# A change to a kernel

A Trainium2 kernel in raw Bass. Each change is traced through the code before it is run; then its result is given, and at the end why.

## The inputs

From the reference program:

~~~python
D_MODEL = 1024
BATCH = 1
SEQ = 256
DEPTH = 2
HEAD_DIM = 64
ROPE_THETA = 10000.0
A_Q_HEADS = 8
A_KV_HEADS = 2
A_WINDOW = 128
A_BLOCK = 128
B_Q_HEADS = 8
B_Q_RANK = 256
B_IDX_HEADS = 8
B_IDX_DIM = HEAD_DIM
B_TOPK_MAX = 256
B_QBLOCK = 128
C_HEADS = 16
C_BLOCK = 256
C_TOPK = 3
C_QCHUNK = 16
D_FF = 4 * D_MODEL
N_EVEN = (DEPTH + 1) // 2
N_ODD = DEPTH // 2
DN_ALPHA = (2 * DEPTH) ** 0.25
DN_BETA = (8 * DEPTH) ** -0.25
LN_EPS = 1e-5
RMS_EPS = 1e-6
AB_WIDTHS = (A_Q_HEADS * HEAD_DIM, A_KV_HEADS * HEAD_DIM, A_KV_HEADS * HEAD_DIM,
             B_Q_RANK, HEAD_DIM, HEAD_DIM, B_IDX_DIM, B_IDX_HEADS)
AB_IN_WIDTH = sum(AB_WIDTHS)
AB_MIX_WIDTH = (A_Q_HEADS + B_Q_HEADS) * HEAD_DIM
C_WIDTH = C_HEADS * HEAD_DIM
N_A_LAYERS = DEPTH // 2
N_B_LAYERS = DEPTH - N_A_LAYERS
HGRN_EXPAND = 128
HGRN_HEADS = D_MODEL // HGRN_EXPAND
HGRN_DK = HGRN_EXPAND
HGRN_DV = D_MODEL // HGRN_HEADS
HGRN_CHUNK = 64
MLA_HEADS = 16
MLA_NOPE = 128
MLA_ROPE = 64
MLA_V = 128
def setup_inputs(seed=0):
    out = dict(first_inputs(seed))
    for name, value in second_inputs(seed + 1).items():
        if name != "x":
            out[name + "_2"] = value
    return out
def setup_inputs(seed=0):
    import zlib
    import numpy as np
    out = dict(_drawn_inputs(seed))
    spreads = {}
    factors = {'ab_q_norm': 8.0,
     'ab_sinks': 6.295,
     'hgrn_norm_2': 3.351,
     'hgrn_g_norm_2': 4.693,
     'mla_norm_2': 8.0,
     'mla_q_norm_2': 8.0,
     'kv_in_norm_2': 8.0,
     'kv_norm_2': 8.0,
     'final_norm_2': 8.807,
     'mlp_norm_2': 4.258}
    for name, (base, spread) in spreads.items():
        noise = np.random.default_rng([zlib.crc32(name.encode()), seed]).standard_normal(out[name].shape)
        drawn = base * np.exp(spread * noise) if base else spread * noise
        out[name] = __import__('jax').numpy.asarray(drawn.astype(out[name].dtype))
    for name, factor in factors.items():
        out[name] = (out[name] * factor).astype(out[name].dtype)
    return out
~~~

## The kernel

This version passes the check below. Parts that the changes do not touch are left out, as marked.

~~~python
import math
import concourse.bass as bass
from concourse import mybir
from contextlib import ExitStack
D = 1024
SEQ = 256
P = 128
TT = SEQ // P
KT = D // P
HD = 64
D_FF = 4 * D
HEADS_A, KV_A, HEADS_B, HEADS_C = 8, 2, 8, 16
# ... lines 13 to 18 left out
LN_EPS, RMS_EPS = 1e-5, 1e-6
# ... lines 20 to 22 left out
SLOTS = 4
AB = 0
M0 = AB + 11
CU = M0 + 32
M1 = CU + 16
HG = M1 + 32
M2 = HG + 20
ML = M2 + 32
M3 = ML + 18
UNITS = M3 + 32
PAIRS = D_FF // 256
COL = {}
# ... lines 35 to 37 left out
    COL[_name] = _at
# ... lines 39 to 62 left out
def two_block_kernel(nc, stream, ada_w, ada_b, x, x_t, pos, cols, ln_g, ln_b, sinks, g_norm, final_norm,
# ... lines 64 to 69 left out
    with ctx:
# ... lines 71 to 74 left out
        raw = sb("raw", [P, SLOTS, UNIT])
# ... lines 76 to 78 left out
        hT = sb("hT", [P, 2, KT, SEQ], f32r)
        hT_hi, hT_lo = hT[:, 0], hT[:, 1]
        R = sb("R", [P, 2, KT, SEQ], f32r)
        A = sb("A", [P, ARENA])
        ident = sb("ident", [P, P])
        perm = sb("perm", [P, P])
        ones = sb("ones", [P, P])
# ... lines 86 to 92 left out
        zero8 = sb("zero8", [P, KT])
# ... lines 94 to 101 left out
        ve = sb("ve", [P, 16])
        nw = sb("nw", [P, 1, 16])
        ss = sb("ss", [P, TT, 2])
        nmr = sb("nmr", [P, TT])
        rstd = sb("rstd", [P, 16])
        sink_n = lb_c[:, 0, :]
        mx, nb, sm, sk, ri = (sb(x_, [P, 4, 2]) for x_ in ("mx", "nb", "sm", "sk", "ri"))
        banks = ctx.enter_context(nc.psum_tensor("banks", [P, 8, 512], f32))
        B = [banks[:, i, :] for i in range(8)]
# ... lines 111 to 119 left out
        def two(v):
            return v.rearrange("p (a b) -> p a b", a=2)
        hTf = arena(HTF, KT, SEQ)
# ... lines 123 to 141 left out
        N = arena(SCR, TT, D)
        rows = arena(SCR + 2048, 2, D)
        u_f = arena(SCR + 4096, 2, 512)
        R_hi, R_lo = R[:, 0], R[:, 1]
        u_hi = [R[:, 0, 2 * i:2 * i + 2, :] for i in range(2)]
        u_lo = [R[:, 1, 2 * i:2 * i + 2, :] for i in range(2)]
# ... lines 148 to 152 left out
        TURNED = HTF + 1536
# ... lines 154 to 156 left out
        C_V, C_QK = SCR, SCR + 2048
        C_TMP = C_QK + 4096
        H_Q, H_K, H_F, H_V, H_G, H_ST = 0, 2048, 4096, 6144, 8192, 10240
        H_S01 = H_ST + 2048
        H_TMP = H_S01 + 1024
# ... lines 162 to 170 stand in the diff
        band_b = A[:, BAND_MASK:BAND_MASK + 192].bitcast(bf16)
# ... lines 172 to 178 left out
        raw_full = [sem(f"raw_full{i}") for i in range(SLOTS)]
        ld_start = [sem(f"ld_start{i}") for i in range(KT)]
        (hi_done, lo_done, unit_done, fill_done, fill_read, u_ready, v_step, y_done, y_read, rstd_ready,
         n_ready, pair_turned, pair_f, pair_ready, x_ready) = map(sem, (
# ... lines 183 to 188 stand in the diff
        ld_adas = [sem(f"ld_ada{i}") for i in range(3)]
        ld_rows = [[sem(f"ld_row_w{i}{j}") for j in range(2)] for i in range(2)]
        silu_ready, row_ready = sem("silu_ready"), sem("row_ready")
        var_ready, root_out, half_set = sem("var_ready"), sem("root_out"), sem("half_set")
# ... lines 193 to 236 left out
        def fills(u, form, src, reader, dsts):
            return [("fill", u, i, len(dsts), form, src, reader, d) for i, d in enumerate(dsts)]
# ... lines 239 to 243 left out
        def rest(u):
            return [("rest", u)]
        def downs(u0, groups, after=None, tiles=range(TT)):
# ... lines 247 to 258 left out
            rope = lambda tile: [("rope", AB_TMP, TURNED, AB_QK + 256 * tile, 512)]
# ... lines 260 to 300 left out
                s += (exps(c) if c >= 0 else []) + fills(u, "T", "h", "rope", [C_TMP]) + rest(u - 1 + SLOTS)
# ... lines 302 to 311 left out
        def hg_steps():
# ... lines 313 to 330 left out
            s += [("first_tile", HG + 16, 0), ("first_tile", HG + 17, 1), ("turn_tile", 1)]
# ... lines 332 to 353 stand in the diff
            for n in range(MLA_HEADS + LAG):
# ... lines 355 to 362 stand in the diff
            return s + downs(ML + 10, list(range(8)), {0: turn_pair("lb", 0) + turn_pair("lb", 1),
                                                       1: turn_pair("lb", 2) + turn_pair("lb", 3)})
# ... lines 365 to 370 stand in the diff
        STEPS += [("finish", 1)] + bound(0, "ln", AB + 10, mod) + [
            ("rows", 0, 1), ("mlp", 0, M0, 2, 1)]
        STEPS += [("finish", 2)] + bound(1, "ln", M0 + 31, mod, lead=(CU, CU + 1)) + [("gate", 2)] + c_steps()
        STEPS += [("finish", 3)] + bound(2, "ln", CU + 15, mod) + [
# ... lines 375 to 381 stand in the diff
        SWAPPED = range(10, 15)
# ... lines 383 to 386 left out
        def D_unit(u0, k):
            return u0 + (2 * k + 2 if k < PAIRS - 1 else 2 * PAIRS - 1)
        LOOPS = (PAIRS - 4) // 2
# ... lines 390 to 397 stand in the diff
                if k == 4:
# ... lines 399 to 417 left out
            def loads(first, last):
                with sp.Fori(first, last) as i:
                    for s in range(SLOTS):
                        sp.wait_ge(lo_done, SLOTS * i + (s + 1 - SLOTS))
                        load(SLOTS * i + s, s)
# ... lines 423 to 430 left out
            for u in range(SLOTS * first, SLOTS * last):
                if 8 + u - (CU + 12) in SWAPPED:
# ... lines 433 to 439 stand in the diff
            for t in range(TT):
                sp.wait_ge(out_ready, t + 1)
                sp.dma_start(out[t * P:(t + 1) * P, :], N[:, t, :]).then_inc(stored, 16)
            sp.wait_ge(stored, 16 * TT)
        @block.tensor
        def _(pe):
# ... lines 446 to 453 left out
            def weights(u):
                pe.wait_ge(lo_done, u + 1)
            def mm3(o, lh, ll, rh, rl, start, stop):
                pe.matmul(o, lh, rh, start=start, stop=False, skip_group_check=True)
                pe.matmul(o, lh, rl, start=False, stop=False, skip_group_check=True)
                return pe.matmul(o, ll, rh, start=False, stop=stop, skip_group_check=True)
# ... lines 460 to 463 left out
            def fill(u, part, parts, form, src, reader):
# ... lines 465 to 469 left out
                if u not in led:
# ... lines 471 to 477 stand in the diff
                        t, h = part // 2, part % 2
# ... lines 479 to 482 left out
                    else:
                        for a in range(1 if form == "Th" else 2):
                            o = bank[:, 256 * a:256 * a + 256]
# ... lines 486 to 493 stand in the diff
                                               wl[:, k, 0:256], k == 0, k == kts - 1)
# ... lines 495 to 498 left out
                    last.then_inc(unit_done if part == parts - 1 else fill_done, 1)
                n["fill"] += 1
                key = {"plain": "plain", "rope": "rope"}.get(reader, "e")
# ... lines 502 to 507 stand in the diff
                        if (t, i) == (0, 1) or (t, i, len(units)) == (1, 0, 1):
# ... lines 509 to 523 left out
            def down(u, s, lh, ll, first, tiles=range(TT)):
# ... lines 525 to 532 left out
                if TT - 1 in tiles:
# ... lines 534 to 540 stand in the diff
                        wait_second()
                    if between is not None:
                        between((i, t, h))
                    c = slice(512 * h, 512 * h + 512)
                    for k in range(2):
                        m = mm3(B[4 + 2 * t + h][:, :], rows_[i][0][:, k, P * t:P * t + P], rows_[i][1][:, k, P * t:P * t + P],
                                w[i][0][:, k, c], w[i][1][:, k, c], False, i == 1 and k == 1)
                    if t == 1 and h == 1:
                        m.then_inc(unit_done, 1)
                    elif i == 1:
                        m.then_inc(y_done, 1)
# ... lines 552 to 585 left out
            def group(b, tiles, by_vector=False):
                claim(b)
                for i, tile in enumerate(tiles):
                    m = pe.transpose(B[b][:, P * i:P * i + P], tile, ident[:, :])
                n["pair"] += 1
# ... lines 591 to 606 stand in the diff
            def duo_qk(g):
# ... lines 608 to 656 left out
            def group_x(b, t, j, by_vector=False):
                pe.wait_ge(y_read, n["y"] + (2 * t + j if n["turned"] == "hg" else 2 * j + t) + 1)
                group(b, [X[:, t, P * f:P * f + P] for f in range(4 * j, 4 * j + 4)], by_vector)
            def among_last(at):
                if at == (1, 0, 1):
                    group_x(2, 0, 0)
# ... lines 663 to 668 stand in the diff
# ... lines 669 to 695 left out
            def mlp(m, u0, s_gate):
                f0, p0 = n["fill"], n["plain"]
                def up(k, kp, u, s):
# ... lines 699 to 706 left out
                    late = isinstance(k, int) and k == 0 and m >= 2
# ... lines 708 to 729 stand in the diff
                    pe.wait_ge(u_ready, PAIRS * m + k + 1)
# ... lines 731 to 749 left out
                if s_gate:
                    pe.wait_ge(late_used, KT * (m + 1))
                    pe.wait_ge(u_sum, PAIRS * (m + 1) - 1)
                    for h in range(2):
# ... lines 754 to 767 stand in the diff
                                  stop=False, skip_group_check=True)
# ... lines 769 to 800 left out
            for step in STEPS:
# ... lines 802 to 849 left out
                elif kind == "rope":
                    if n["turn"] in SWAPPED:
                        n["turn"] += 1
                        continue
# ... lines 854 to 872 stand in the diff
# ... lines 873 to 934 left out
                elif kind in ("down", "last"):
# ... lines 936 to 951 left out
                    else:
                        weights(u + 1)
                        pe.wait_ge(*made[(names[g[1] // 4], g[1] % 4)])
                        down_last(u, [rows_of(g_) for g_ in g], lambda: None,
# ... lines 956 to 962 stand in the diff
# ... lines 963 to 1023 left out
        def _(act):
# ... lines 1025 to 1030 left out
            def ahead(u, i=0):
                if isinstance(i, int) and u + SLOTS >= UNITS:
                    return
                v = u + SLOTS
                hi(4 * i + v if not isinstance(i, int) else v, v % SLOTS, i + (v // SLOTS + 1))
            def turned(b, j, scale, bias):
                t = j // 2 % 2
                n["pair"] += 1
                act.wait_ge(pair_turned, n["pair"] - 4)
                for i in range(4):
                    k = 4 * (j % 2) + i
                    ins = act.activation(hTf[:, k, P * t:P * t + P], B[b][:, P * i:P * i + P], ACT.Identity,
                                         scale=scale[:, k:k + 1], bias=bias[:, k:k + 1])
                ins.then_inc(pair_f, 1)
# ... lines 1045 to 1152 left out
            for step in STEPS:
# ... lines 1154 to 1199 left out
                elif kind == "fill":
# ... lines 1201 to 1203 left out
                    else:
                        n["part"] += 1
# ... lines 1206 to 1212 stand in the diff
                            act.activation(dst, two(bank[:, :]), ACT.Copy).then_inc(fill_read, 1)
# ... lines 1214 to 1222 left out
                    else:
# ... lines 1224 to 1228 left out
                        elif reader == "gate":
                            act.activation(dst, two(bank[:, :]), ACT.Copy, scale=0.5)
# ... lines 1231 to 1237 stand in the diff
                    act.wait_ge(pair_ready, n["pair"] - 1)
                    act.wait_ge(pair_turned, n["pair"] - 4)
                    for k in range(2):
                        ins = act.activation(cT_f[:, k, :], B[(n["fill"] + 1) % 2][:, 256 * k:256 * k + 256], ACT.Identity,
# ... lines 1242 to 1251 stand in the diff
                    h = a[0]
# ... lines 1253 to 1322 left out
                elif kind == "bound":
# ... lines 1324 to 1326 left out
                    def square(t):
                        if what == "lnrms":
                            act.wait_ge(x_ready, TT * n["x"] + t + 1)
                        for h in range(2):
                            if what != "lnrms":
                                act.wait_ge(y_read, 4 * b + 2 * t + h + 1)
# ... lines 1333 to 1338 stand in the diff
                            turned(2, 0, *scales)
# ... lines 1340 to 1366 left out
                    for t in range(TT if what != "lnrms" else 0):
# ... lines 1368 to 1370 left out
                        if what != "final":
# ... lines 1372 to 1375 left out
                            else:
# ... lines 1377 to 1383 stand in the diff
                    mlp(a[0], a[1], a[2], a[3])
# ... lines 1385 to 1416 left out
        def _(g):
# ... lines 1418 to 1420 left out
            def root(c0, w, done):
                made[0] += 1
                g.wait_ge(var_ready, made[0])
                g.tensor_tensor(rstd[:, c0:c0 + w], ve[:, c0:c0 + w], minus_half[:, 0:w], ALU.pow).then_inc(done, 1)
# ... lines 1425 to 1436 stand in the diff
                            root(t, 1, root_out)
# ... lines 1438 to 1440 left out
        def _(v):
            n = dict(step=0, plain=0, rope=0, pair=0, e=0, row=0, n=0, gates=0, x=0, y=0, sq=0, root=0, out=0, half=0, f=0, staged=0, u={})
            def link(ins):
                n["step"] += 1
                ins.then_inc(v_step, 1)
                v.wait_ge(v_step, n["step"])
            def mark(ins):
                n["step"] += 1
                ins.then_inc(v_step, 1)
# ... lines 1450 to 1460 stand in the diff
                variance(t, rms).then_inc(var_ready, 1)
# ... lines 1462 to 1466 left out
            def split(f, hi, lo):
# ... lines 1468 to 1471 left out
                v.tensor_tensor(lo, f, hi, ALU.subtract).then_inc(pair_ready, 1)
            def split_tile(t, hi, lo):
# ... lines 1474 to 1479 stand in the diff
            def ada(s, k, part):
# ... lines 1481 to 1498 left out
                def square(k, kp, step, u_free):
                    v.wait_ge(fill_read, k + (p0 + 1))
                    if isinstance(k, int) and k < 2:
                        v.tensor_tensor(u_f[:, kp, :], u_f[:, kp, :], u_f[:, kp, :], ALU.mult).then_inc(u_sum, 1)
                        v.wait_ge(u_sum, k + (PAIRS * m + 1))
                        step -= 1
                    else:
                        v.tensor_tensor(two(u_f[:, kp, :]), banks[:, 2 * kp:2 * kp + 2, 0:256], two(u_f[:, kp, :]),
                                        ALU.add).then_inc(u_sum, 1)
                        v.wait_ge(u_sum, k + (PAIRS * m + 1))
                        v.scalar_tensor_tensor(out=u_f[:, kp, :], in0=u_f[:, kp, :], scalar=0.0, in1=u_f[:, kp, :],
                                               op0=ALU.max, op1=ALU.mult).then_inc(v_step, 1)
                        v.wait_ge(v_step, step + 1)
                    if u_free is not None:
                        v.wait_ge(unit_done, u_free + 1)
                    v.tensor_copy(u_hi[kp], two(u_f[:, kp, :])).then_inc(v_step, 1)
                    v.wait_ge(v_step, step + 2)
                    v.tensor_tensor(u_lo[kp], two(u_f[:, kp, :]), u_hi[kp], ALU.subtract).then_inc(u_ready, 1)
# ... lines 1517 to 1638 left out
            for step in STEPS:
# ... lines 1640 to 1689 left out
                elif kind == "rope":
# ... lines 1691 to 1703 left out
                    if dst == AB_QK + 256 * 12:
# ... lines 1705 to 1710 stand in the diff
                        mark(v.tensor_tensor(shape(tb), shape(f), cos, ALU.mult))
# ... lines 1712 to 1718 left out
                    v.tensor_tensor(d, d, tb, ALU.add).then_inc(roped, 1)
                elif kind == "ada":
# ... lines 1721 to 1734 stand in the diff
                elif kind == "turn2":
# ... lines 1736 to 1743 stand in the diff
# ... lines 1744 to 1813 left out
                elif kind == "bound":
# ... lines 1815 to 1819 left out
                    def residual(t, halves=(0, 1)):
                        for h in halves:
# ... lines 1822 to 1826 left out
                            if b < 4:
                                ins = v.tensor_tensor(N[:, t, c], y[:, :], gate_r[:, c], ALU.mult)
                            elif b - 1 in LATE:
                                ins = v.scalar_tensor_tensor(out=X[:, t, c], in0=y[:, :], scalar=nmr[:, t:t + 1], in1=X[:, t, c],
                                                             op0=ALU.mult, op1=ALU.add)
                            else:
                                ins = v.tensor_tensor(X[:, t, c], y[:, :], X[:, t, c], ALU.add)
# ... lines 1834 to 1836 left out
# ... lines 1837 to 1843 stand in the diff
                        ins = (v.tensor_scalar(N[:, 1, 0:512], X[:, 1, 0:512], rstd[:, 1:2], None, ALU.mult) if rms else
                               v.tensor_scalar(N[:, 1, 0:512], X[:, 1, 0:512], mv[:, 1, 0:1], rstd[:, 1:2],
# ... lines 1846 to 1868 stand in the diff
# ... lines 1869 to 1878 left out
                    def square_root(t):
# ... lines 1880 to 1882 left out
                        v.tensor_scalar(ve[:, t:t + 1], ve[:, t:t + 1], 1.0 / D, RMS_EPS, ALU.mult, ALU.add).then_inc(var_ready, 1)
                        n["root"] += 1
# ... lines 1885 to 1890 stand in the diff
                        residual(1, (0,))
# ... lines 1892 to 2052 left out
        order = [up[0]]
# ... lines 2054 to 2058 left out
    aq, ak, av, cq, bk, bv, bik, biw = np.split(ab, np.cumsum([512, 128, 128, RANK, HD, HD, HD]), axis=1)
    kt = np.concatenate([ak[:, :64], ak[:, :64], ak[:, 64:], ak[:, 64:], bk, bk, bik, bik], axis=1)
# ... lines 2061 to 2066 left out
    stream = np.concatenate([
        wide(cq), wide(np.concatenate([av, bv, biw, z(56)], axis=1)), wide(kt),
        rank(np.concatenate([g["ab_w_uiq"][0], g["ab_w_uq"][0]], axis=1)), wide(aq), tall(g["ab_w_out"][0]),
        mlp(g["mlp_w1"][0], g["mlp_w2"][0]),
        cqkv[2], np.stack([cqkv[i][j] for j in range(4) for i in range(2)]), tall(g["c_w_out"][0]),
        mlp(g["mlp_w1"][1], g["mlp_w2"][1]),
# ... lines 2073 to 2125 left out
~~~

## The check

Each version is built for the chip and then run in the instruction-level simulator with its race detector on. The run must end, and the outputs must be finite and agree with the reference within bounds. A version can fail by a data race, a semaphore race, a deadlock, NaN or inf, wrong values, a read of memory that it has not written, or a refusal by the build. The simulator fills memory that was never written with NaN and refuses most reads of bytes that still belong to an earlier tile.

## Change 1, to the kernel above

~~~diff
--- before.py
+++ after.py
@@ -162,9 +162,11 @@
         H_GN = H_TMP + 2048
         H_E = H_GN + P
         L_QN, L_KN, L_QR, L_KR, L_V = 2048, 6144, 10240, 12288, 12544
-        L_C = {"ckv": L_V, "dq": L_V + 512}
+        L_C = {"ckv": L_V, "dq": L_QN}
         L_TMP = L_V + 1024
-        L_TURNED = L_V + 2048
+        L_TURNED = L_V + 3072
+        L_DIAG = L_TURNED + 256
+        L_SECOND = (L_V + 2560, L_V + 3584)
         assert max(L_V + 4096, H_E + 1024, C_TMP + 1024, AB_MASK + 224) <= ARENA and max(C_TMP + 1024, AB_MASK + 224) <= BAND_MASK
         score = A[:, AB_SCORE:AB_SCORE + 384]
         chosen_b = A[:, AB_MASK:AB_MASK + 192].bitcast(bf16)
@@ -183,6 +185,7 @@
             "hi_done", "lo_done", "unit_done", "fill_done", "fill_read", "u_ready", "v_step", "y_done", "y_read",
             "rstd_ready", "n_ready", "pair_turned", "pair_f", "pair_ready", "x_ready"))
         u_sum = sem("u_sum")
+        second_read, second_f, second_ready, scale_ready = map(sem, ("second_read", "second_f", "second_ready", "scale_ready"))
         ld_xt = [sem(f"ld_xt{i}") for i in range(2)]
         ld_late = [sem(f"ld_late{i}") for i in range(2)]
         late_used, late_bias, late_zero = map(sem, ("late_used", "late_bias", "late_zero"))
@@ -332,22 +335,22 @@
             return s + [("first_tile", HG + 18, 2), ("first_tile", HG + 19, 3), ("second_tile", HG + 16)]
         def mla_steps():
             ckv, dq = (A[:, L_C[k_]:L_C[k_] + 512] for k_ in ("ckv", "dq"))
-            s = fills(ML, "N", "h", "plain", [two(ckv)])
-            s += [("second", 0)] + fills(ML + 1, "Th", "h", "rope", [L_TMP])
-            s += [("second", 1), ("norm2", ckv, ML)] + fills(ML + 2, "N", "R", "plain", [two(dq)]) + rest(ML + 4)
-            s += [("turn2", ckv, COL["kv"], "ckv", ML + 2)] + rest(ML + 5)
-            s += [("rope", L_TMP, L_TURNED, L_KR, 256), ("norm2", dq, ML + 2)]
-            f = fills(ML + 3, "T", "ckv", "plain", [A[:, L_KN + 512 * i:][:, 0:512] for i in range(4)])
-            s += f[0:3] + [("turn2", dq, COL["mla_q"], "cq", 0)] + rest(ML + 6) + f[3:] + rest(ML + 7)
-            for i, f in enumerate(fills(ML + 4, "T", "cq", "rope", [L_TMP] * 4)):
-                s += [f] + ([("rope", L_TMP, L_TURNED, L_QR + 512 * (i - 1), 512)] if i else [])
-            s += [("rope", L_TMP, L_TURNED, L_QR + 512 * 3, 512)]
+            s = fills(ML, "N", "h", "plain", [two(ckv)]) + [("second", 0)] + fills(ML + 1, "Th", "h", "rope", [L_TMP])
+            s += [("norm2", ckv, ML), ("second", 1)] + rest(ML + 3)
+            s += [("turn2", ckv, COL["kv"], "ckv", ML + 2), ("ahead", ML), ("ahead", ML + 1)]
+            s += fills(ML + 2, "N", "R", "plain", [two(dq)]) + rest(ML + 4) + [("norm2", dq, ML + 2)]
+            s += fills(ML + 3, "T", "ckv", "plain", [A[:, L_KN + 512 * i:][:, 0:512] for i in range(4)]) + rest(ML + 5)
             v = arena(L_V, TT, 2 * D)
             def values(u, j):
                 return fills(u, "W", "ckv", "plain",
                              [v[:, t, 1024 * j + 512 * h:1024 * j + 512 * h + 512] for t in range(TT) for h in range(2)])
-            s += rest(ML + 8) + values(ML + 5, 0) + rest(ML + 9)
-            s += fills(ML + 6, "T", "cq", "plain", [A[:, L_QN + 512 * i:][:, 0:512] for i in range(4)]) + rest(ML + 10)
+            f = values(ML + 4, 0)
+            s += f[0:2] + [("turn2", dq, COL["mla_q"], "cq", 0), ("rope", L_TMP, L_TURNED, L_KR, 256)] + f[2:] + rest(ML + 6)
+            rope = lambda i: [("rope", L_TMP, L_TURNED, L_QR + 512 * i, 512)]
+            f = fills(ML + 5, "T", "cq", "rope", [L_TMP] * 4)
+            q = fills(ML + 6, "T", "cq", "plain", [A[:, L_QN + 512 * i:][:, 0:512] for i in range(4)])
+            s += f[0:2] + rope(0) + q[0:1] + f[2:3] + rope(1) + q[1:2] + f[3:4] + rope(2) + q[2:3] + rope(3) + q[3:4]
+            s += rest(ML + 7)
             late = fills(ML + 7, "T", "ckv", "plain", [A[:, L_KN + 2048 + 512 * i:][:, 0:512] for i in range(4)])
             late += values(ML + 8, 1)
             late += fills(ML + 9, "T", "cq", "plain", [A[:, L_QN + 2048 + 512 * i:][:, 0:512] for i in range(4)])
@@ -355,8 +358,8 @@
                 s += [("head", n)]
                 take = 2 if n % 2 else 1
                 s, late = s + late[:take], late[take:]
-                if n in (3, 6, 8):
-                    s += rest({3: ML + 11, 6: ML + 12, 8: ML + 13}[n])
+                for u in {0: (ML + 8,), 2: (ML + 9,), 4: (ML + 10, ML + 11), 6: (ML + 12,), 8: (ML + 13,)}.get(n, ()):
+                    s += rest(u)
                 if n in (11, 13, 15, 17):
                     s += turn_pair("la", (n - 11) // 2)
             assert not late
@@ -365,6 +368,7 @@
         own = lambda name, at=0: (vec[:, COL[name] + at:COL[name] + at + KT], zero8)
         mod = (sc_c, bi_c)
         LATE = (4, 6)
+        RAW = (4, 5, 6)
         def bound(b, what, last_unit, sb_, second=None, lead=()):
             return [("bound", b, what, last_unit, sb_, second, lead)]
         STEPS = [("start",), ("finish", 0)] + ab_steps()
@@ -375,7 +379,7 @@
             ("rows", 1, 1), ("mlp", 1, M1, None, 3)]
         STEPS += bound(3, "lnrms", M1 + 31, own("hgrn"), lead=(HG, HG + 1)) + hg_steps()
         STEPS += bound(4, "rms", HG + 19, own("mlp")) + [("mlp", 2, M2, None, None)]
-        STEPS += bound(5, "rms", M2 + 31, own("kv_in"), own("mla"), lead=(ML,)) + mla_steps()
+        STEPS += bound(5, "rms", M2 + 31, own("kv_in"), own("mla")) + mla_steps()
         STEPS += bound(6, "rms", ML + 17, own("mlp", 8)) + [("final_row",), ("mlp", 3, M3, None, None)]
         STEPS += bound(7, "final", M3 + 31, None)
         rope_to = [step[1:] for step in STEPS if step[0] == "rope"]
@@ -390,8 +394,8 @@
         block = ctx.enter_context(nc.Block())
         @block.sync
         def _(sp):
-            def load(u, s):
-                sp.dma_start(raw[:, s, :], stream[u]).then_inc(raw_full[s], 16)
+            def load(u, s, src=None):
+                sp.dma_start(raw[:, s, :], stream[u if src is None else src]).then_inc(raw_full[s], 16)
             sp.dma_start(vec[:, :], cols).then_inc(ld_vec, 16)
             for k in range(KT):
                 sp.dma_start(start_w[k], ada_w[0, k, :, 0:2 * D]).then_inc(ld_start[k], 16)
@@ -433,7 +437,13 @@
                     swap(8 + u - (CU + 12))
                 sp.wait_ge(lo_done, u + 1 - SLOTS)
                 load(u, u % SLOTS)
-            loads(last, UNITS // SLOTS)
+            swapped = {ML + 4: ML + 5, ML + 5: ML + 4}
+            at, after = (ML + 4) // SLOTS, (ML + 5) // SLOTS + 1
+            loads(last, at)
+            for u in range(SLOTS * at, SLOTS * after):
+                sp.wait_ge(lo_done, u + 1 - SLOTS)
+                load(u, u % SLOTS, swapped.get(u, u))
+            loads(after, UNITS // SLOTS)
             for u in range(UNITS // SLOTS * SLOTS, UNITS):
                 sp.wait_ge(lo_done, u + 1 - SLOTS)
                 load(u, u % SLOTS)
@@ -471,7 +481,7 @@
                     claim(b)
                     if part == 0:
                         weights(u)
-                    if u and src != "R":
+                    if u and src != "R" and u != ML:
                         pe.wait_ge(pair_ready, made[src])
                     last = None
                     if form == "W":
@@ -486,8 +496,16 @@
                             for k in range(kts):
                                 if u == 0 and a == 0 and k % 2 == 0:
                                     pe.wait_ge(pair_ready, k // 2 + 1)
-                                if src == "R" and k == 0:
-                                    pe.wait_ge(pair_ready, made["R"] - 2 * (1 - a))
+                                if u == ML and k % 4 == 0:
+                                    if (a, k) == (0, 4):
+                                        group_x(5, 1, 1, True)
+                                        n["y"] += 2 * TT
+                                        made["h"] = n["pair"]
+                                    pe.wait_ge(pair_ready, made["raw"] + 2 * a + k // 4)
+                                if src == "R" and k % 4 == 0:
+                                    if (a, k) == (1, 0):
+                                        turn_latent(A[:, L_C["ckv"]:L_C["ckv"] + 512], "ckv")
+                                    pe.wait_ge(second_ready, 2 * a + k // 4 + 1)
                                 if form == "N":
                                     at = P * a
                                     last = mm3(o, hh[:, k, at:at + P], hl[:, k, at:at + P], wh[:, k, 0:256],
@@ -502,6 +520,13 @@
                 n[key] += 1
                 held[b] = ({"plain": fill_read, "rope": turn_f, "e": e_done}[key], n[key])
                 ready[(u, part)] = ({"plain": fill_read, "rope": roped, "e": silu_done}[key], n[key])
+            def turn_latent(c, name):
+                n["c"] += 1
+                pe.wait_ge(consts_ready, 2)
+                pe.wait_ge(o_ready, n["c"])
+                t2 = two(c)
+                group((n["fill"] + 1) % 2, [t2[:, t, P * f:P * f + P] for f in range(2) for t in range(TT)])
+                made[name] = n["pair"]
             def lead(units):
                 for t in range(TT):
                     for i, u in enumerate(units):
@@ -534,7 +559,8 @@
                     m.then_inc(unit_done, 1)
             def down_last(u, rows_, wait_second, between=None):
                 w = [parts_of(u + i, 2) for i in range(2)]
-                order = ([(0, 0, 0), (0, 0, 1), (1, 0, 0), (1, 0, 1), (0, 1, 0), (1, 1, 0), (0, 1, 1), (1, 1, 1)] if between is None
+                order = ([(0, 0, 0), (0, 0, 1), (1, 0, 0), (1, 0, 1), (0, 1, 0), (1, 1, 0), (0, 1, 1), (1, 1, 1)]
+                         if between in (None, among_first)
                          else [(0, 0, 0), (0, 1, 0), (1, 0, 0), (1, 1, 0), (0, 0, 1), (1, 0, 1), (0, 1, 1), (1, 1, 1)])
                 for i, t, h in order:
                     if (i, t, h) == (1, 0, 0):
@@ -591,16 +617,15 @@
                 m.then_inc(pair_turned, 1)
                 n["staged" if by_vector else "f"] += 1
                 held[b] = (staged, n["staged"]) if by_vector else (pair_f, n["f"])
-            def groups(t, banks=None):
-                n["norm"] += banks is None
+            def groups(t):
+                n["norm"] += 1
                 for j in range(2):
-                    if banks is None and t == 1 and j == 0:
+                    if t == 1 and j == 0:
                         n["half"] += 1
                         pe.wait_ge(half_ready, n["half"])
-                    elif banks is None:
+                    else:
                         pe.wait_ge(n_ready, n["norm"])
-                    group((banks or (2 * t, 2 * t + 1))[j], [N[:, t, P * f:P * f + P] for f in range(4 * j, 4 * j + 4)],
-                          banks is None and t == 1 and j == 0)
+                    group(2 * t + j, [N[:, t, P * f:P * f + P] for f in range(4 * j, 4 * j + 4)], t == 1 and j == 0)
             def all_of(units):
                 for u in units:
                     pe.wait_ge(*ready[(u, max(part for u_, part in ready if u_ == u))])
@@ -663,6 +688,14 @@
                     group_x(3, 1, 0)
                 elif at == (1, 1, 1):
                     group_x((n["fill"] + 1) % 2, 0, 1)
+            def among_first(at):
+                if at == (0, 1, 0):
+                    made["raw"] = n["pair"] + 1
+                    group_x(2, 0, 0)
+                elif at == (1, 1, 0):
+                    group_x(3, 0, 1)
+                elif at == (1, 1, 1):
+                    group_x(4, 1, 0)
             def qk(k):
                 h, bank = head(k), B[4 + k % 2]
                 all_of(h["units"])
@@ -708,22 +741,25 @@
                     order = [(a, kt) for a in range(2) for kt in range(KT)]
                     if late:
                         order = [(a, kt) for half in range(2) for a in range(2) for kt in range(4 * half, 4 * half + 4)]
+                    if not first:
+                        for kt in range(KT):
+                            for a in range(2):
+                                pe.matmul(two(B[2 * kp + a]), wh[:, kt, P * a:P * a + P], hT[:, :, kt, :], start=kt == 0,
+                                          stop=False, skip_group_check=True)
+                            for a in range(2):
+                                last = pe.matmul(B[2 * kp + a][:, 0:256], wl[:, kt, P * a:P * a + P], hT_hi[:, kt, :],
+                                                 start=False, stop=kt == KT - 1, skip_group_check=True)
+                        last.then_inc(unit_done, 1)
+                        return
                     for a, kt in order:
                         if isinstance(k, int) and k == 0 and a == 0 and kt % 4 == 0:
                             pe.wait_ge(pair_ready, n["pair"] - (0 if kt or m == 2 else 1))
                         if late and (a, kt) == (1, 0):
                             group_x(2, 1, 1, True)
                             n["y"] += 2 * TT
-                        if first:
-                            last = mm3(B[(f0 + kp) % 2][:, 256 * a:256 * a + 256],
-                                       wh[:, kt, P * a:P * a + P], wl[:, kt, P * a:P * a + P],
-                                       hT_hi[:, kt, :], hT_lo[:, kt, :], kt == 0 and not (late and a), kt == KT - 1)
-                            continue
-                        bank = B[2 * kp + a]
-                        pe.matmul(two(bank), wh[:, kt, P * a:P * a + P], hT[:, :, kt, :], start=kt == 0, stop=False,
-                                  skip_group_check=True)
-                        last = pe.matmul(bank[:, 0:256], wl[:, kt, P * a:P * a + P], hT_hi[:, kt, :], start=False,
-                                         stop=kt == KT - 1, skip_group_check=True)
+                        last = mm3(B[(f0 + kp) % 2][:, 256 * a:256 * a + 256],
+                                   wh[:, kt, P * a:P * a + P], wl[:, kt, P * a:P * a + P],
+                                   hT_hi[:, kt, :], hT_lo[:, kt, :], kt == 0 and not (late and a), kt == KT - 1)
                     last.then_inc(unit_done, 1)
                 def dn(k, kp, u, s, first=False):
                     pe.wait_ge(lo_done, u + 1)
@@ -754,14 +790,14 @@
                         mm = pe.matmul(B[h][:, :], ones[:, :], gate_r[:, 512 * h:512 * h + 512], start=True, stop=True)
                     mm.then_inc(gate_ps, 1)
                     n["gates"] += 1
-                weights(D_unit(u0, k))
-                pe.wait_ge(u_ready, PAIRS * m + k)
-                down_last(D_unit(u0, k - 1), [(u_hi[j], u_lo[j]) for j in ((k - 1) % 2, k % 2)],
-                          lambda: pe.wait_ge(u_ready, PAIRS * m + k + 1))
                 n["fill"] += PAIRS
                 n["plain"] += PAIRS
                 for b in range(4):
                     held[b] = (gate_read, n["gates"]) if s_gate and b < 2 else (u_sum, PAIRS * (m + 1) - 1 + b // 2)
+                weights(D_unit(u0, k))
+                pe.wait_ge(u_ready, PAIRS * m + k)
+                down_last(D_unit(u0, k - 1), [(u_hi[j], u_lo[j]) for j in ((k - 1) % 2, k % 2)],
+                          lambda: pe.wait_ge(u_ready, PAIRS * m + k + 1), among_first if m == 2 else None)
             def bias_rows(b, row, n_):
                 for q in range(n_):
                     m = pe.matmul(B[b][32 * q:32 * q + 32, :], ones[0:1, 0:32], row[0:1, 512 * q:512 * q + 512], start=True,
@@ -854,19 +890,17 @@
                     pe.wait_ge(turn_f, n["turn"] + 1)
                     claim(2)
                     buf, w = a[0] + 512 * (n["turn"] % 2), a[3]
-                    pe.matmul(B[2][:, 0:w], perm[:, :], A[:, buf:buf + w], start=True, stop=True).then_inc(turn_ps, 1)
+                    turn = pe.matmul(B[2][:, 0:w], perm[:, :], A[:, buf:buf + w], start=True, stop=True)
+                    if w == 256:
+                        pe.wait_ge(scale_ready, 1)
+                        turn = pe.matmul(B[2][:, 256:512], ones[:, :], A[:, L_DIAG:L_DIAG + 256], start=True, stop=True,
+                                         skip_group_check=True)
+                    turn.then_inc(turn_ps, 1)
                     n["turn"] += 1
                     held[2] = (roped, n["turn"])
                 elif kind == "turn2":
-                    n["c"] += 1
-                    pe.wait_ge(consts_ready, 2)
-                    pe.wait_ge(o_ready, n["c"])
-                    t2 = two(a[0])
-                    group((n["fill"] + 1) % 2, [t2[:, t, P * f:P * f + P] for f in range(2) for t in range(TT)])
-                    made[a[2]] = n["pair"]
-                elif kind == "second":
-                    groups(a[0], (2, 3))
-                    made["R"] = n["pair"]
+                    if a[2] != "ckv":
+                        turn_latent(a[0], a[2])
                 elif kind == "index":
                     h = a[0]
                     if h == 0:
@@ -956,7 +990,7 @@
                                   among_last if n["turned"] == "lb" else None)
                 elif kind == "bound":
                     b, what, _, _, second, units = a
-                    if b in LATE:
+                    if b in RAW:
                         continue
                     n["y"] += 2 * TT
                     pe.wait_ge(gate_read, n["gates"])
@@ -1206,7 +1240,7 @@
                         act.wait_ge(fill_done, n["part"])
                     bank = B[n["fill"] % 2]
                     act.wait_ge(x_ready, TT * n["x"]) if n["x"] else None
-                    if u == ML + 5 and part == 0:
+                    if u == ML + 8 and part == 0:
                         act.wait_ge(roped, n["rope"])
                     if reader == "plain":
                         if len(dst.shape) == 3:
@@ -1231,7 +1265,7 @@
                         act.activation(e, bank[:, :], ACT.Tanh, scale=0.5).then_inc(e_done, 1)
                         n["e"] += 1
                     n["fill"] += 1
-                    if part == parts - 1 and not CU + 4 <= u < CU + 12:
+                    if part == parts - 1 and not CU + 4 <= u < CU + 12 and u not in (ML, ML + 1):
                         ahead(u)
                 elif kind == "turn2":
                     n["pair"] += 1
@@ -1242,10 +1276,15 @@
                                              scale=vec[:, a[1] + k:a[1] + k + 1], bias=zero8[:, 0:1])
                     ins.then_inc(pair_f, 1)
                 elif kind == "second":
-                    for j in range(2):
-                        if j == 0:
-                            act.wait_ge(pair_ready, n["pair"])
-                        turned(2 + j, 2 * a[0] + j, *SECOND)
+                    j = a[0]
+                    act.wait_ge(pair_turned, n["pair"] - 1 + j - 4)
+                    act.wait_ge(second_ready, j + 1)
+                    if j:
+                        act.wait_ge(pair_ready, n["pair"])
+                    for i in range(4):
+                        ins = act.activation(A[:, L_SECOND[j] + P * i:][:, 0:P], B[4 + j][:, P * i:P * i + P], ACT.Identity,
+                                             scale=SECOND[0][:, 4 * j + i:4 * j + i + 1], bias=zero8[:, 0:1])
+                    ins.then_inc(second_f, 1)
                 elif kind == "ada" and a[1] + 1 < KT:
                     load_ada(a[0], a[1] + 1, a[2])
                 elif kind == "index":
@@ -1333,6 +1372,18 @@
                             c = slice(512 * h, 512 * h + 512)
                             ins = act.activation(N[:, t, c], X[:, t, c], ACT.Square, accum_out=ss[:, t, h:h + 1])
                         ins.then_inc(sq_done, 1)
+                    if b == 5:
+                        act.wait_ge(second_read, 1)
+                        turned(2, 0, *scales)
+                        turned(3, 1, *scales)
+                        square(0)
+                        turned(4, 2, *scales)
+                        n["pair"] += 1
+                        square(1)
+                        for u in (last_unit - 1, last_unit):
+                            ahead(u)
+                        SECOND = second
+                        continue
                     if b in LATE:
                         if b == 4:
                             ahead(last_unit - 3)
@@ -1377,7 +1428,6 @@
                                 turned(0, 0, *scales)
                             turned(2 * t + 1, 2 * t + 1, *scales)
                             ahead(last_unit - 1 + t)
-                    SECOND = second
                     if a[0] < 4:
                         n["x"] += 1
                 elif kind == "mlp":
@@ -1425,12 +1475,14 @@
             for step in STEPS:
                 kind, a = step[0], step[1:]
                 if kind == "norm2":
+                    if a[1] == ML:
+                        root(2, 2, root_out)
                     root(0, 2, root_out)
                 elif kind == "hg_out":
                     root(8 * a[0], 8, root_out)
                 elif kind == "bound":
                     b, what = a[0], a[1]
-                    if b in LATE:
+                    if b in RAW:
                         continue
                     for t in range(TT):
                         if b < 4:
@@ -1450,11 +1502,11 @@
             def root_made():
                 n["out"] += 1
                 v.wait_ge(root_out, n["out"])
-            def variance(t, rms):
+            def variance(t, rms, eps=RMS_EPS):
                 if rms:
                     link(v.scalar_tensor_tensor(out=ve[:, t:t + 1], in0=mv[:, t, 0:1], scalar=mv[:, t, 0:1],
                                                 in1=mv[:, t, 1:2], op0=ALU.mult, op1=ALU.add))
-                    return v.tensor_scalar(ve[:, t:t + 1], ve[:, t:t + 1], RMS_EPS, None, ALU.add)
+                    return v.tensor_scalar(ve[:, t:t + 1], ve[:, t:t + 1], eps, None, ALU.add)
                 return v.tensor_scalar(ve[:, t:t + 1], mv[:, t, 1:2], LN_EPS, None, ALU.add)
             def row_root(t, rms):
                 link(v.bn_aggr(mv[:, t, :], bn[:, t, :, :]))
@@ -1474,6 +1526,13 @@
                 for j in range(2):
                     c = slice(4 * j, 4 * j + 4)
                     split(hTf[:, c, P * t:P * t + P], hi[:, c, P * t:P * t + P], lo[:, c, P * t:P * t + P])
+            def second_split(t, j):
+                c, q = slice(4 * j, 4 * j + 4), slice(P * t, P * t + P)
+                f = A[:, L_SECOND[j]:L_SECOND[j] + 512].rearrange("p (k s) -> p k s", k=4)
+                if t:
+                    v.wait_ge(second_f, j + 1)
+                link(v.tensor_copy(R_hi[:, c, q], f))
+                v.tensor_tensor(R_lo[:, c, q], f, R_hi[:, c, q], ALU.subtract).then_inc(second_ready, 1)
             def low(u, s):
                 v.wait_ge(hi_done, u + 1)
                 v.tensor_tensor(w_lo[:, s, :], raw[:, s, :], w_hi[:, s, :], ALU.subtract).then_inc(lo_done, 1)
@@ -1705,6 +1764,13 @@
                         v.wait_ge(gate_used, 2)
                     d, f, tb = A[:, dst:dst + w], A[:, tmp:tmp + w], A[:, turned_at:turned_at + w]
                     v.wait_ge(pair_ready, n["pair"])
+                    if w == 256:
+                        mark(v.tensor_tensor(d, f, cos, ALU.mult))
+                        v.wait_ge(turn_ps, r + 1 - sum(q < r for q in SWAPPED))
+                        link(v.tensor_tensor(tb, B[2][:, 0:w], sin, ALU.mult))
+                        link(v.tensor_tensor(d, d, tb, ALU.add))
+                        v.tensor_tensor(d, d, B[2][:, 256:512], ALU.mult).then_inc(roped, 1)
+                        continue
                     if r in SWAPPED or r - 1 in SWAPPED:
                         v.wait_ge(roped, r)
                     if r in SWAPPED:
@@ -1721,14 +1787,24 @@
                     ada(a[0], a[1], a[2])
                 elif kind == "norm2":
                     c = two(a[0])
+                    if a[1] == ML:
+                        for t in range(TT):
+                            n["sq"] += 1
+                            v.wait_ge(sq_done, n["sq"])
+                        link(v.tensor_tensor(ve[:, 2:4], ss[:, :, 0], ss[:, :, 1], ALU.add))
+                        link(v.tensor_scalar(ve[:, 2:4], ve[:, 2:4], 1.0 / D, RMS_EPS, ALU.mult, ALU.add))
+                        v.tensor_scalar(nw[:, 0, 0:2], ve[:, 2:4], RMS_EPS, None, ALU.mult).then_inc(var_ready, 1)
+                        n["out"] += 1
                     v.wait_ge(fill_read, n["u"][a[1]])
                     for t in range(TT):
                         link(v.bn_stats(bn[:, t, 0, :], c[:, t, :]))
                         link(v.bn_aggr(mv[:, t, :], bn[:, t, 0:1, :]))
-                        ins = variance(t, True)
+                        ins = variance(t, True, nw[:, 0, t:t + 1] if a[1] >= ML else RMS_EPS)
                         if t == 0:
                             link(ins)
                     ins.then_inc(var_ready, 1)
+                    if a[1] == ML:
+                        second_split(1, 0)
                     root_made()
                     link(v.tensor_scalar(c[:, 0, :], c[:, 0, :], rstd[:, 0:1], None, ALU.mult))
                     v.tensor_scalar(c[:, 1, :], c[:, 1, :], rstd[:, 1:2], None, ALU.mult).then_inc(o_ready, 1)
@@ -1736,8 +1812,11 @@
                     if a[3]:
                         v.wait_ge(unit_done, a[3])
                     split(cT_f, *C_T[a[2]])
-                elif kind == "second":
-                    split_tile(a[0], R_hi, R_lo)
+                elif kind == "second" and a[0] == 1:
+                    for t in range(TT):
+                        ins = v.tensor_scalar(A[:, L_DIAG + P * t:][:, 0:P], ident[:, :], rstd[:, 2 + t:3 + t], None, ALU.mult)
+                    ins.then_inc(scale_ready, 1)
+                    second_split(1, 1)
                 elif kind == "index":
                     h = a[0]
                     v.wait_ge(ix_relu, h + 1)
@@ -1837,7 +1916,7 @@
                             if b < 4:
                                 link(v.scalar_tensor_tensor(out=X[:, t, c], in0=X[:, t, c], scalar=ALPHA, in1=N[:, t, c],
                                                             op0=ALU.mult, op1=ALU.add))
-                            if b < 4 or t == 1 and b not in LATE:
+                            if b < 4 or t == 1 and b not in RAW:
                                 (link if h else mark)(v.bn_stats(bn[:, t, h, :], X[:, t, c]))
                     def half(rms):
                         v.wait_ge(rstd_ready, n["root"])
@@ -1846,23 +1925,23 @@
                                                ALU.subtract, ALU.mult))
                         n["half"] += 1
                         ins.then_inc(half_ready, 1)
-                    def stage():
+                    def stage(bank=2):
                         n["pair"] += 1
                         v.wait_ge(pair_turned, n["pair"] - 4)
-                        c, q = slice(4, 8) if b in LATE else slice(0, 4), slice(P, 2 * P)
+                        c, q = slice(4, 8) if b in RAW else slice(0, 4), slice(P, 2 * P)
                         if what == "ln":
                             for k in range(4):
                                 ins = v.tensor_scalar(hTf[:, k, q], B[2][:, P * k:P * k + P], a[3][0][:, k:k + 1],
                                                       a[3][1][:, k:k + 1], ALU.mult, ALU.add)
                         else:
-                            ins = v.tensor_tensor(hTf[:, c, q], B[2][:, :].rearrange("p (k s) -> p k s", k=4),
+                            ins = v.tensor_tensor(hTf[:, c, q], B[bank][:, :].rearrange("p (k s) -> p k s", k=4),
                                                   a[3][0][:, c].unsqueeze(2).to_broadcast([P, 4, P]), ALU.mult)
                         ins.then_inc(staged, 1)
                         n["staged"] += 1
                         v.wait_ge(staged, n["staged"])
                         link(v.tensor_copy(hT_hi[:, c, q], hTf[:, c, q]))
                         v.tensor_tensor(hT_lo[:, c, q], hTf[:, c, q], hT_hi[:, c, q], ALU.subtract).then_inc(pair_ready, 1)
-                        if b not in LATE:
+                        if b not in RAW:
                             c = slice(4, 8)
                             split(hTf[:, c, q], hT_hi[:, c, q], hT_lo[:, c, q])
                     def affine(t):
@@ -1885,6 +1964,27 @@
                     def split_part(t, j):
                         c, q = slice(4 * j, 4 * j + 4), slice(P * t, P * t + P)
                         split(hTf[:, c, q], hT_hi[:, c, q], hT_lo[:, c, q])
+                    if b == 5:
+                        first = n["pair"] + 1
+                        def second_scaled(j):
+                            v.wait_ge(pair_turned, first + j - 4)
+                            f = A[:, L_SECOND[j]:L_SECOND[j] + 512].rearrange("p (k s) -> p k s", k=4)
+                            v.tensor_tensor(f, B[2 + j][:, :].rearrange("p (k s) -> p k s", k=4),
+                                            second[0][:, 4 * j:4 * j + 4].unsqueeze(2).to_broadcast([P, 4, P]),
+                                            ALU.mult).then_inc(second_read, 1)
+                            v.wait_ge(second_read, j + 1)
+                            second_split(0, j)
+                        residual(0)
+                        second_scaled(0)
+                        residual(1, (0,))
+                        split_part(0, 0)
+                        split_part(0, 1)
+                        residual(1, (1,))
+                        split_part(1, 0)
+                        stage(5)
+                        second_scaled(1)
+                        low(last_unit - 1 + SLOTS, (last_unit - 1) % SLOTS)
+                        continue
                     if b == 4:
                         residual(0)
                         low(last_unit - 3 + SLOTS, (last_unit - 3) % SLOTS)
~~~

### Trace

1. Hunks in order.
- Layout: dq to L_QN; L_TURNED moved; L_DIAG and L_SECOND added in arena A.
- Semaphores second_read, second_f, second_ready, scale_ready.
- mla_steps reordered; units ML+4 and ML+5 exchange roles; rests moved.
- RAW = (4, 5, 6); bound 5 loses its lead.
- Sync: swapped stream loads among units 144..151.
- PE: fill waits for ML and "R", turn_latent, among_first (banks 2, 3, 4), bank 5 transposed inside fill ML, `up` reordered, held set before down_last, a diag matmul in bank 2.
- ACT: "second" and bound 5 rewritten; aheads of ML, ML+1 moved.
- GpSimd: root(2, 2).
- Vector: eps operand, second_split, rope w == 256, DIAG, bound 5.

2. Layout. L_V = 12544, so ckv is 12544..13056, L_TMP 13568..14592, L_SECOND 15104..15616 and 16128..16640, L_TURNED from 15616, L_DIAG 15872..16128. v ends at 16640, the old asserted bound. The KR rope uses 256 columns at 15616, clear of DIAG. The 512-wide ropes cover DIAG, but the vector engine reaches them after KR, which waited turn_ps after the diag matmul. values(ML+4, 0) writes 12544..13568 and 14592..15616. The last 512 are L_SECOND[0]; they follow fill ML+2, which waited second_ready 4. values(ML+8, 1) covers L_TMP and L_TURNED, closed by `if u == ML + 8 and part == 0` with its roped wait.

3. Stream. The unit bases give ML = 143, so ML+4 = 147: at = 36, after = 148//4+1 = 38. Loops cover up to 143, 144..151, then 152 on. Loads 147 and 148 read sources 148 and 147; the slot remains u % 4. Both units change form in mla_steps to match.

4. Does second_split(0, 0) overwrite u_hi, which lives in R, while mlp 2 still multiplies it? It writes R columns 0:128 only. down reads `[:, k, P * t:P * t + P]`, so t = 0 uses those columns. With among_first the order is (0,0,0), (0,0,1), (1,0,0), (1,0,1), then group_x(2, 0, 0). The Trainium skill's TensorE page states that matmuls start and complete in program order, so pair_turned for that group comes after the last t = 0 read. Columns 128:256 are written by second_split(1, *), after all downs. That hazard is covered.

5. group_x waits. n["y"] is 20 before bound 5, if n["turned"] is still "hg". The waits are y_read 21, 22, 23, then 24. The vector order residual(0), residual(1,(0,)), residual(1,(1,)) produces just those. y_done order is t0h0, t0h1, t1h0; t1h1 raises unit_done. Group 23 needs (1,1,0), already issued; 24 sits inside fill ML, after (1,1,1). No circular wait. Bank 4 (y t0h0) and bank 5 (t0h1) were read by 21 and 22. Claims on banks 2, 3 see u_sum 48, because held is now set before down_last.

6. Bank conflicts between ACT and Vector. Bank 2: Vector second_scaled(0), then ACT turned(2, 0) after second_read 1. Bank 3: ACT turned(3, 1), whose pair_f is consumed by split_part(0, 1), then Vector second_scaled(1). Bank 4: ACT alone, turned(4, 2) then second 0. Bank 5: stage(5), then second_scaled(1), second_ready 2, then ACT second 1. For bank 3, held is only pair_f while Vector reads later; but every PE fill from ML+2 has passed second_ready 2, which follows that read. Ordered.

7. pair counts. With first = F, Vector waits F-4 for second_scaled(0) and F+1-4 for second_scaled(1); three splits bring n["pair"] to F+2, and stage makes F+3. ACT does three turned plus one bare increment: F+3. second 0 waits F+2-4, second 1 F+3-4 and pair_ready F+3. PE: made["raw"] = F; fill ML waits F, F+1 (after issuing group F+3), F+2, F+3. Agreement throughout. pair_f rises by three and PE's n["f"] by three; the fourth is staged.

8. L_SECOND handover. Vector writes it and waits second_read j+1; second_split(0, j) reads it and increments second_ready; ACT rewrites after second_ready j+1 and increments second_f; second_split(1, j) waits second_f j+1. second_ready rises t0j0, t0j1, t1j0, t1j1, matching PE's `2 * a + k // 4 + 1`.

9. Deadlock around fill ML+2: PE at (a, k) = (1, 0) runs turn_latent, needing o_ready. Vector norm2 needs sq_done twice, fill_read of ML, second_f 1 and two roots. ACT second 0 needs pair_turned F+2-4 and second_ready 1. ACT turn2 then waits for the transposes, which PE issues without the ML+2 evacuation. The bank is `(n["fill"] + 1) % 2` with n["fill"] not yet raised on PE, and ACT reaches turn2 before the ML+2 fill: the same number. Vector turn2 waits unit_done ML+2, that is unit ML+1, already issued. No cycle.

10. Weight pipeline. ACT bound 5 casts ML+2, ML+3 after square(1), which waits y_read 24, hence the last unit_done. Then ML+4, ML+5 by the "ahead" steps, ML+6 to ML+13 by fills. Lows: ML+2 in bound 5, rest ML+3, ML+4, and so on. Heads: late parts done are 4 at n = 2, 9 at n = 5, 12 at n = 7. rest(ML+11) at n = 4 needs unit ML+7 finished (4 parts); ML+12 at 6 needs 8; ML+13 at 8 needs 12. All met. The handler for "ahead" stands in lines left out.

11. Arithmetic. Raw c divided by sqrt(m + eps·ve) equals the normalised result, with ve = mean square + eps; nw holds eps·ve for both latents. KR is not normalised, so it needs rstd per token: ones times diag(rstd) gives it on every partition in B[2][:, 256:512]. The second matmul's start clears written-bits of the bank, but not the data of columns 0:256, as the skill's PSUM page says; nothing accumulates there after. The final multiply has one PSUM operand, legal.

12. Same-engine reads. Is nw, written with only var_ready, safe to read as a scalar? Linked bn_stats, bn_aggr and the fused op lie between, in order on the vector queue, each waited. ve[:, 2:4] is linked. rstd[:, 2:4] is read after root_made: n["out"] rose twice, so both roots are in. In the KR rope, mark then link waits the cumulative v_step, so d is written before the add.

13. `up` for later pairs: two banks, each with start at kt == 0, and the wide matmul comes first; the wl product then adds to 0:256. unit_done is on the last. The skipped pair_ready wait belongs to k == 0, taken to be a `first` unit. Rope buffers: f0 and f1 of ML+5 run two ahead as before. The units awaited by each head, and the shapes of cos and sin, are left out.

14. Nothing printed breaks. The riskiest access is the R write under mlp 2's final down, closed by the among_first order and its pair_turned wait. The remaining doubt sits in unseen handlers. The forecast is that the version passes.

Verdict before the run: it passes the check (chance of passing: 78 in 100).

### Result

The version passed the check.

## Why change 1 passed

A near version failed with a data race:

~~~text
PsumBankConflict: PSUM bank conflict (core 0): DVE READ(banks) and the earlier Activation READ(banks) both use PSUM bank 2, partitions 0-31, and nothing orders them: the earlier instruction is Activation instruction #581 and engine DVE is only synchronized with Activation instructions through #577.
Prior Instruction I-7423 : ACT Activation out=[dt.float32@A_set+768:[[16640, 128], [1, 128]]] in=[dt.float32@banks_set+1408:[[4096, 128], [1, 128]], dt.float32@zero8_set+3:[[8, 128], [1, 1]], dt.float32@vec_set+95:[[134, 128], [1, 1]], 0] func=ActivationFunctionType.Identity  update:S[pair_f]++1
[cut]
~~~

From that version to this one:

~~~diff
--- before.py
+++ after.py
@@ -186,5 +186,5 @@
             "rstd_ready", "n_ready", "pair_turned", "pair_f", "pair_ready", "x_ready"))
         u_sum = sem("u_sum")
-        second_f, second_ready, scale_ready = map(sem, ("second_f", "second_ready", "scale_ready"))
+        second_read, second_f, second_ready, scale_ready = map(sem, ("second_read", "second_f", "second_ready", "scale_ready"))
         ld_xt = [sem(f"ld_xt{i}") for i in range(2)]
         ld_late = [sem(f"ld_late{i}") for i in range(2)]
@@ -1280,4 +1280,6 @@
                     act.wait_ge(pair_turned, n["pair"] - 1 + j - 4)
                     act.wait_ge(second_ready, j + 1)
+                    if j:
+                        act.wait_ge(pair_ready, n["pair"])
                     for i in range(4):
                         ins = act.activation(A[:, L_SECOND[j] + P * i:][:, 0:P], B[4 + j][:, P * i:P * i + P], ACT.Identity,
@@ -1372,4 +1374,5 @@
                         ins.then_inc(sq_done, 1)
                     if b == 5:
+                        act.wait_ge(second_read, 1)
                         turned(2, 0, *scales)
                         turned(3, 1, *scales)
@@ -1967,6 +1970,8 @@
                             v.wait_ge(pair_turned, first + j - 4)
                             f = A[:, L_SECOND[j]:L_SECOND[j] + 512].rearrange("p (k s) -> p k s", k=4)
-                            link(v.tensor_tensor(f, B[2 + j][:, :].rearrange("p (k s) -> p k s", k=4),
-                                                 second[0][:, 4 * j:4 * j + 4].unsqueeze(2).to_broadcast([P, 4, P]), ALU.mult))
+                            v.tensor_tensor(f, B[2 + j][:, :].rearrange("p (k s) -> p k s", k=4),
+                                            second[0][:, 4 * j:4 * j + 4].unsqueeze(2).to_broadcast([P, 4, P]),
+                                            ALU.mult).then_inc(second_read, 1)
+                            v.wait_ge(second_read, j + 1)
                             second_split(0, j)
                         residual(0)
~~~

PSUM bank 2 is the tight place. One transposed group there is now read by two engines: the vector engine in `second_scaled(0)`, and ScalarE in `turned(2, 0, *scales)`.

The deciding rule is on the PSUM skill page: two engines may not touch one bank and quadrant together, reads included. The simulator's message applies the same rule.

The passing version orders the pair. The vector read ends with `.then_inc(second_read, 1)`, and ScalarE runs `act.wait_ge(second_read, 1)` before its first read.

The near version had neither line. Its message names I-7423, an Identity read at `banks_set+1408`. That is 2·512 + 384, the fourth 128-column piece of bank 2, with `pair_f` incremented, so it matches `turned(2, 0)`. The DVE instruction is cut from the message; it is likely the bank 2 read in `second_scaled(0)`. Its `link` only waited on the vector engine's own step count.

Bank 3 runs the other way round: ScalarE reads first, and `split_part(0, 1)` comes before `second_scaled(1)`. Bank 5 is ordered by `act.wait_ge(second_ready, j + 1)`, since `stage(5)` waits for its own read before `second_split(0, 1)`. By the code, the added `pair_ready` wait is not what closes the reported pair.

The trace in hindsight. Step 6 decided it: it named bank 2 and "ACT turned(2, 0) after second_read 1", the wait whose absence the near run reports. The closing step ranked the R write under the last down product as riskiest; that is also closed by the code, but the near version broke at bank 2.

Recounted and right: ML = 143, at = 36, after = 38, y_read 21 to 24, u_sum 48, late parts 4, 9 and 12.

Steps 5, 10 and 13 leaned on left-out lines: the value of `n["turned"]`, the "ahead" handler, the rope buffers and the shapes of cos and sin. Step 6 also relied on `split` waiting for `pair_f`, which is not printed. The pass settles these for the simulator only; a chip is not run.

To carry over. When a change gives one PSUM bank a second reader on another engine, find the semaphore that orders the two reads; a wait each reader has on the producer, or on its own engine's steps, does not order them.
